# A change to a kernel

A Trainium2 kernel in Tile. Each change is traced through the code before it is run; then its result is given, and at the end why.

## The inputs

From the reference program:

~~~python
D_MODEL = 1024
BATCH = 1
SEQ = 128
DEPTH = 2
DEC_BATCH = 1
DEC_SEQ = 256
PAST_LEN = 128
GRID_W = 64
N_MIXERS = 2
N_ATTN_LAYERS = (DEPTH + 1) // 2
N_GMLP_LAYERS = DEPTH // 2
N_HEADS = 16
HEAD_DIM = D_MODEL // N_HEADS
NA_ROWS = 8
NA_COLS = 16
Q_BLOCK = 128
CHUNK = 128
GMLP_WIDTH = 2 * D_MODEL
GMLP_GROUPS = 16
GMLP_GROUP_DIM = GMLP_WIDTH // GMLP_GROUPS
FFN_DIM = 2816
CONV_W = 3
EPS = 1e-6
kernel_name = 'hybrid_natten_gmlp_diffusion_step'
_drawn_inputs = setup_inputs
def setup_inputs(seed: int = 0) -> dict:
    key = jax.random.key(seed)
    ks = jax.random.split(key, 24)
    D, E, F, G = D_MODEL, GMLP_WIDTH, FFN_DIM, GMLP_GROUPS
    nrm = jax.random.normal
    return {
        'x_prompt': nrm(ks[0], (BATCH, SEQ, D), jnp.float32),
        'x_sample': nrm(ks[1], (DEC_BATCH, DEC_SEQ, D), jnp.float32),
        'cache_k': nrm(ks[2], (DEC_BATCH, N_ATTN_LAYERS, N_HEADS, PAST_LEN, HEAD_DIM), jnp.float32),
        'cache_v': nrm(ks[3], (DEC_BATCH, N_ATTN_LAYERS, N_HEADS, PAST_LEN, HEAD_DIM), jnp.float32),
        'c': nrm(ks[4], (DEC_BATCH, D), jnp.float32),
        'c_ctx': nrm(ks[5], (D,), jnp.float32),
        'w_ada': nrm(ks[6], (DEPTH, D, 6 * D), jnp.float32) * D ** -0.5,
        'b_ada': nrm(ks[7], (DEPTH, 6 * D), jnp.float32) * 0.01,
        'norm_mix_g': 1.0 + 0.02 * nrm(ks[8], (DEPTH, D), jnp.float32),
        'norm_ffn_g': 1.0 + 0.02 * nrm(ks[9], (DEPTH, D), jnp.float32),
        'norm_final_g': 1.0 + 0.02 * nrm(ks[10], (D,), jnp.float32),
        'w_qkv': nrm(ks[11], (N_ATTN_LAYERS, D, 3 * D), jnp.float32) * D ** -0.5,
        'w_attn_out': nrm(ks[12], (N_ATTN_LAYERS, D, D), jnp.float32) * D ** -0.5,
        'rpb': 0.2 * nrm(ks[13], (N_ATTN_LAYERS, N_HEADS, 2 * NA_ROWS - 1, 2 * NA_COLS - 1), jnp.float32),
        'w_gmlp_in': nrm(ks[14], (N_GMLP_LAYERS, D, 2 * E), jnp.float32) * D ** -0.5,
        'g_gmlp_v': 1.0 + 0.02 * nrm(ks[15], (N_GMLP_LAYERS, E), jnp.float32),
        'w_spatial': nrm(ks[16], (N_GMLP_LAYERS, G, CHUNK, CHUNK), jnp.float32) * CHUNK ** -0.5,
        'b_spatial': 1.0 + 0.01 * nrm(ks[17], (N_GMLP_LAYERS, G, CHUNK), jnp.float32),
        'w_gmlp_out': nrm(ks[18], (N_GMLP_LAYERS, E, D), jnp.float32) * E ** -0.5,
        'w_ffn_up': nrm(ks[19], (DEPTH, D, 2 * F), jnp.float32) * D ** -0.5,
        'w_ffn_conv': nrm(ks[20], (DEPTH, CONV_W, 2 * F), jnp.float32) * CONV_W ** -0.5,
        'b_ffn_conv': 0.01 * nrm(ks[21], (DEPTH, 2 * F), jnp.float32),
        'w_ffn_down': nrm(ks[22], (DEPTH, F, D), jnp.float32) * F ** -0.5,
    }
def setup_inputs(seed=0):
    import zlib
    import numpy as np
    out = dict(_drawn_inputs(seed))
    spreads = {}
    factors = {'norm_mix_g': 3.261,
     'norm_ffn_g': 2.982,
     'norm_final_g': 24.02,
     'rpb': 22.872,
     'g_gmlp_v': 186.898,
     'b_spatial': 200.0,
     'b_ffn_conv': 7.213,
     'cache_k': 8.0,
     'cache_v': 8.0}
    for name, (base, spread) in spreads.items():
        noise = np.random.default_rng([zlib.crc32(name.encode()), seed]).standard_normal(out[name].shape)
        drawn = base * np.exp(spread * noise) if base else spread * noise
        out[name] = __import__('jax').numpy.asarray(drawn.astype(out[name].dtype))
    for name, factor in factors.items():
        out[name] = (out[name] * factor).astype(out[name].dtype)
    return out
~~~

## The kernel

This version passes the check below.

~~~python
from contextlib import ExitStack
import concourse.bass as bass
import concourse.tile as tile
from concourse import mybir
from concourse.masks import make_identity
from concourse._compat import with_exitstack
F32 = mybir.dt.float32
F32R = mybir.dt.float32r
BF16 = mybir.dt.bfloat16
AF = mybir.ActivationFunctionType
ALU = mybir.AluOpType
AX = mybir.AxisListType
P = 128
D = 1024
KD = D // P
NPR = 128
NSA = 256
NT = NPR + NSA
GROUPS = ((0, 0, NPR), (1, NPR, NT))
HD = 64
NPAIR = 8
E2 = 2048
NG = 16
FF = 2816
KF = FF // P
EPS = 1e-6
FAR = 1e30
SM, CM, GM, SF, CF, GF = range(6)
O_MIXG, O_FFNG, O_FIN, O_GV, O_CW, O_CB = 0, 16, 32, 40, 56, 320
NPRM = 408
ADA_BUFS = 4
@with_exitstack
def backbone(ctx: ExitStack, tc: tile.TileContext, x_in, cond_in, condr_in, b_ada_in, prm_in,
             ckT_in, cv_in, wsT_in, bs_in, rpb_in, w_ada, w_ada0, w_adaT, w_qk, w_v, w_o, w_gu, w_gv,
             w_gout, w_up, w_down, y_out, skT_out, sv_out):
    nc = tc.nc
    PSUM = bass.MemoryType.PSUM
    cst = ctx.enter_context(tc.tile_pool(name="cst", bufs=1))
    stg = ctx.enter_context(tc.tile_pool(name="stg", bufs=3))
    whp = ctx.enter_context(tc.tile_pool(name="whp", bufs=5))
    wlp = ctx.enter_context(tc.tile_pool(name="wlp", bufs=5))
    adp = ctx.enter_context(tc.tile_pool(name="adp", bufs=ADA_BUFS))
    hp = ctx.enter_context(tc.tile_pool(name="hp", bufs=1))
    tmp = ctx.enter_context(tc.tile_pool(name="tmp", bufs=1))
    ps_mm = ctx.enter_context(tc.tile_pool(name="ps_mm", bufs=3, space=PSUM))
    ps_sc = ctx.enter_context(tc.tile_pool(name="ps_sc", bufs=2, space=PSUM))
    ps_ta = ctx.enter_context(tc.tile_pool(name="ps_ta", bufs=1, space=PSUM))
    ps_tb = ctx.enter_context(tc.tile_pool(name="ps_tb", bufs=1, space=PSUM))
    ps_ad = ctx.enter_context(tc.tile_pool(name="ps_ad", bufs=1, space=PSUM))
    def bank(pool):
        return pool.tile([P, 512], F32, name="bank", tag="bank")
    written = tc.manual_schedule(engines={mybir.EngineType.PE, mybir.EngineType.Activation,
                                          mybir.EngineType.DVE, mybir.EngineType.SP})
    written.__enter__()
    xs = [wlp.tile([P, D], F32R, name="lo", tag="lo").bitcast(F32) for _ in range(3)]
    for b in range(3):
        (nc.sync, nc.scalar)[b % 2].dma_start(xs[b], x_in[b])
    x = [cst.tile([P, NT], F32, name=f"x{k}") for k in range(KD)]
    cond = cst.tile([P, KD, 2], F32, name="cond")
    nc.gpsimd.dma_start(cond, cond_in)
    b_ada = cst.tile([P, 2, 48], F32, name="b_ada")
    nc.gpsimd.dma_start(b_ada, b_ada_in)
    prm = cst.tile([P, NPRM], F32, name="prm")
    nc.gpsimd.dma_start(prm, prm_in)
    zero = cst.tile([P, 1], F32, name="zero")
    nc.vector.memset(zero, 0.0)
    nc.scalar.activation(zero, zero, AF.Silu)
    fill = cst.tile([P, 512], BF16, name="fill")
    nc.vector.memset(fill, 1.0)
    cond_s = cst.tile([P, KD, 32], F32, name="cond_s")
    nc.vector.memset(cond_s, 0.0)
    ident = cst.tile([P, P], F32, name="ident")
    make_identity(nc, ident)
    ones = cst.tile([P, P], F32, name="ones")
    nc.vector.memset(ones, 1.0)
    mhalf = cst.tile([P, 4], F32, name="mhalf")
    nc.vector.memset(mhalf, -0.5)
    def col(o):
        return prm[:, o:o + 1]
    def load(src, ahead=0):
        a, b = src.shape[1], src.shape[2]
        n = a * b
        st = stg.tile([P, 1024], F32, name="st", tag="st")
        hi = whp.tile([P, 1024], F32R, name="hi", tag="hi")
        nc.sync.dma_start(st[:, :n].rearrange("p (a b) -> p a b", b=b), src)
        lo = wlp.tile([P, 1024], F32R, name="lo", tag="lo")
        with tc.high_priority(ahead):
            nc.scalar.copy(hi[:, :n], st[:, :n])
            nc.vector.tensor_tensor(lo[:, :n], st[:, :n], hi[:, :n].bitcast(F32), ALU.subtract)
        return (hi[:, :n].rearrange("p (a b) -> p a b", b=b),
                lo[:, :n].rearrange("p (a b) -> p a b", b=b))
    def mac(out, a, b, start, stop):
        nc.tensor.matmul(out, a[0], b[0], start=start, stop=False)
        nc.tensor.matmul(out, a[0], b[1], start=False, stop=False)
        nc.tensor.matmul(out, a[1], b[0], start=False, stop=stop)
    def split(hi, lo, src):
        nc.scalar.copy(hi, src)
        nc.vector.tensor_tensor(lo, src, hi.bitcast(F32), ALU.subtract)
    mods = [cst.tile([P, 6, KD, 2], F32, name=f"mod{l}") for l in range(2)]
    def gain(l, pc, ks):
        g = (O_MIXG if pc == CM else O_FFNG) + 8 * l
        n = ks.stop - ks.start
        nc.vector.scalar_tensor_tensor(
            mods[l][:, pc, ks], mods[l][:, pc, ks], 1.0,
            prm[:, g + ks.start:g + ks.stop].unsqueeze(2).to_broadcast([P, n, 2]),
            ALU.add, ALU.mult)
    def ada_load(f, late=False):
        w = []
        for hf in range(2):
            st = adp.tile([P, D], F32, name="adw", tag="adw")
            if late:
                nc.vector.memset(st[:, 0:1], 0.0)
            w.append(st.rearrange("p (a b) -> p a b", b=256))
            nc.sync.dma_start(w[hf], w_ada0[f, hf])
        return w
    def ada_products(w):
        pa = bank(ps_ad)
        for kk in range(4):
            for hf in range(2):
                for q in range(2):
                    j = 2 * hf + q
                    nc.tensor.matmul(pa[32 * j:32 * j + 32, 0:P], cond_s[:, 4 * hf + kk, :],
                                     w[hf][:, kk, P * q:P * q + P], start=(kk == 0),
                                     stop=(kk == 3), tile_position=(0, 32 * j))
        sb = tmp.tile([P, 256], F32, name="ada_sb", tag="ada_sb")
        nc.scalar.copy(sb[:, :P], pa[:, :P])
        return sb
    def ada_turned(f, sb, tp):
        nc.tensor.transpose(tp[:, :P], sb[:, :P], ident)
        t = tp[:, :P].rearrange("p (h q r) -> p h q r", h=2, r=32)
        m = mods[0][:, 0:2, f]
        nc.vector.tensor_tensor(m, t[:, 0, :, 0:2],
                                b_ada[:, 0, 0:16].rearrange("p (q k) -> p q k", q=2)[:, :, f]
                                .unsqueeze(2).to_broadcast([P, 2, 2]), ALU.add)
        nc.vector.tensor_tensor(m, m, t[:, 1, :, 0:2], ALU.add)
        gain(0, CM, slice(f, f + 1))
    class Ada:
        def __init__(self):
            order = [(0, GM), (0, SF), (0, CF)]
            self.todo = [(l, pc, k) for l, pc in order for k in range(KD)]
            self.ready = []
            self.pa = self.done = None
        def load(self, n):
            for _ in range(n):
                if len(self.ready) == ADA_BUFS or not self.todo:
                    return
                l, pc, k = self.todo.pop(0)
                t = adp.tile([P, D], F32, name="adw", tag="adw")
                nc.sync.dma_start(t, w_ada[k * P:(k + 1) * P, (pc - GM) * D:(pc - GM + 1) * D])
                self.ready.append((l, pc, k, t))
        def run(self, n):
            for _ in range(n):
                if not self.ready:
                    self.load(1)
                self.one(*self.ready.pop(0))
        def one(self, l, pc, k, t):
            self.flush()
            if k == 0:
                self.pa = bank(ps_ad)
            for j in range(4):
                nc.tensor.matmul(self.pa[32 * j:32 * j + 32, 0:256], cond_s[:, k, :],
                                 t[:, 256 * j:256 * j + 256], start=(k == 0),
                                 stop=(k == KD - 1), tile_position=(0, 32 * j))
            if k == KD - 1:
                sb = tmp.tile([P, 256], F32, name="ada_sb", tag="ada_sb")
                nc.scalar.copy(sb, self.pa[:, 0:256])
                self.done = (l, pc, sb)
        def flush(self):
            if self.done is None:
                return
            l, pc, sb = self.done
            self.done = None
            tp = bank(ps_tb)
            for b in range(2):
                nc.tensor.transpose(tp[:, b * P:(b + 1) * P], sb[:, b * P:(b + 1) * P], ident)
            m = mods[l][:, pc]
            nc.vector.tensor_tensor(
                m.rearrange("p (j b) c -> p j b c", b=2),
                tp[:, 0:256].rearrange("p (b j r) -> p j b r", b=2, r=32)[:, :, :, 0:2],
                b_ada[:, l, pc * 8:pc * 8 + 8].rearrange("p (j b) -> p j b", b=2)
                .unsqueeze(3).to_broadcast([P, 4, 2, 2]), ALU.add)
            if pc == CF:
                gain(l, pc, slice(0, KD))
    ada = Ada()
    class AdaV:
        def __init__(self):
            self.cs = self.junk = None
            def both(l, p, q):
                return [(l, pc, k) for k in range(KD) for pc in (p, q)]
            def one(l, p):
                return [(l, p, k) for k in range(KD)]
            self.todo = (both(1, SM, CM)[:8]
                         + [t for k in range(KD) for t in ((0, GF, k), both(1, SM, CM)[8 + k])]
                         + one(1, GM) + both(1, SF, CF) + one(1, GF))
        def start(self, pool):
            self.cs = [pool.tile([P, D], F32, name=f"cs{c}") for c in range(2)]
            self.junk = pool.tile([P, D], BF16, name="junk")
            for c in range(2):
                nc.sync.dma_start(self.cs[c], condr_in[c:c + 1, :].partition_broadcast(P))
                nc.scalar.activation(self.cs[c], self.cs[c], AF.Silu)
        def run(self, n):
            for _ in range(n):
                l, pc, k = self.todo.pop(0)
                t = adp.tile([P, D], F32, name="adw", tag="adw")
                nc.sync.dma_start(t, w_adaT[l, pc, k])
                m = mods[l][:, pc, k]
                for c in range(2):
                    tc.keep_in_program_order(nc.vector.tensor_tensor_reduce(
                        self.junk, t, self.cs[c], 1.0, 0.0, ALU.mult, ALU.add, m[:, c:c + 1]))
                nc.vector.tensor_scalar(m, m, b_ada[:, l, pc * 8 + k:pc * 8 + k + 1], None, ALU.add)
                if pc in (CM, CF):
                    gain(l, pc, slice(k, k + 1))
    ada_v = AdaV()
    def mod(l, pc, k, c):
        return mods[l][:, pc, k, c:c + 1]
    sq = {}
    def square(k, tag="t384", apart=True):
        sq["last"] = None
        if k == 0:
            sq["acc"] = tmp.tile([P, NT], F32, name="sqacc", tag="sqacc")
            nc.scalar.activation(sq["acc"], x[k], AF.Square)
            return
        t = tmp.tile([P, NT], F32, name="t384", tag=tag, bufs=2 if tag == "t384" else 1)
        nc.scalar.activation(t, x[k], AF.Square)
        if k < KD - 1 or not apart:
            nc.vector.tensor_tensor(sq["acc"], sq["acc"], t, ALU.add)
        else:
            sq["last"] = t
    def sums(pin=False, between=None):
        ss = bank(ps_tb)
        srcs = [src for src in (sq["acc"], sq["last"]) if src is not None]
        for i, src in enumerate(srcs):
            if i and between is not None:
                between()
            for b in range(3):
                mm = nc.tensor.matmul(ss[:, 2 * b:2 * b + 2], src[:, b * P:(b + 1) * P], ones[:, 0:2],
                                 start=(i == 0 and b == 0), stop=(i == len(srcs) - 1 and b == 2))
                if pin:
                    tc.keep_in_program_order(mm)
        return ss
    def inverse(ss):
        v = tmp.tile([P, 4], F32, name="rv", tag="rv", bufs=2)
        return rsqrt(ss[:, 0:6].rearrange("p (b c) -> p b c", c=2)[:, :, 0], v[:, 0:3], 1.0 / D)
    def rms():
        return spread(inverse(sums()))
    def spread(r):
        R = bank(ps_tb)
        for b in range(3):
            mm = nc.tensor.matmul(R[:, b * P:(b + 1) * P], r[:, b:b + 1].to_broadcast([P, P]), ident,
                                  start=True, stop=True)
        return R
    def rsqrt(src, v, scale):
        n = v.shape[1]
        nc.vector.tensor_scalar(v, src, scale, EPS, ALU.mult, ALU.add)
        y = tmp.tile([P, 4], F32, name="ry", tag="ry", bufs=2)[:, :n]
        nc.gpsimd.tensor_tensor(y, v, mhalf[:, :n], ALU.pow)
        t = tmp.tile([P, 4], F32, name="rt", tag="rt", bufs=2)[:, :n]
        nc.vector.tensor_tensor(t, y, y, ALU.mult)
        nc.vector.scalar_tensor_tensor(t, t, -0.5, v, ALU.mult, ALU.mult)
        r = tmp.tile([P, 4], F32, name="rr", tag="rr", bufs=2)[:, :n]
        nc.vector.scalar_tensor_tensor(r, t, 1.5, y, ALU.add, ALU.mult)
        return r
    hhi = hp.tile([P, KD, NT + 2], F32R, name="hhi")
    hlo = hp.tile([P, KD, NT + 2], F32R, name="hlo")
    def modulated(l, shift, scale, k, R):
        u = tmp.tile([P, NT], F32, name="t384", tag="t384", bufs=2)
        for c, a, b in GROUPS:
            nc.vector.scalar_tensor_tensor(u[:, a:b], x[k][:, a:b], mod(l, scale, k, c),
                                           R[:, a:b], ALU.mult, ALU.mult)
            nc.scalar.activation(hhi[:, k, a:b], u[:, a:b], AF.Identity,
                                 bias=mod(l, shift, k, c))
            nc.vector.scalar_tensor_tensor(hlo[:, k, a:b], u[:, a:b], mod(l, shift, k, c),
                                           hhi[:, k, a:b].bitcast(F32),
                                           ALU.add, ALU.subtract)
    def early(nxt, k):
        l, shift, scale = nxt
        split(hhi[:, k, NT:], hlo[:, k, NT:], mods[l][:, shift, k])
        for c, a, b in GROUPS:
            g = mod(l, scale, k, c)
            nc.scalar.activation(hhi[:, k, a:b], x[k][:, a:b], AF.Copy, scale=g)
            nc.vector.scalar_tensor_tensor(hlo[:, k, a:b], x[k][:, a:b], g,
                                           hhi[:, k, a:b].bitcast(F32), ALU.mult, ALU.subtract)
    def norm_first(nxt, units):
        w = [load(u) for u in units]
        Rp = rms()
        R = tmp.tile([P, NT], F32, name="R0", tag="R0")
        nc.scalar.copy(R, Rp[:, :NT])
        ps = [bank(q) for q in (ps_mm, ps_mm, ps_sc, ps_ta)[:len(w)]]
        for k in range(KD):
            for wi, p in zip(w, ps):
                mac(p[:, :NT + 2], wsel(wi, k, slice(0, P)), h(k, slice(0, NT + 2)),
                    k == 0, k == KD - 1)
        for k in range(KD):
            modulated(*nxt, k, R)
        return ps, R
    def late(ps, R, wkp):
        t = wkp.tile([P, NT], F32, name="lt", tag="lt")
        c = wkp.tile([P, 2], F32, name="lc", tag="lc")
        nc.vector.tensor_tensor(t, ps[:, :NT], R, ALU.mult)
        nc.vector.tensor_copy(c, ps[:, NT:NT + 2])
        return t, c
    def h(k, s=slice(0, NT)):
        return hhi[:, k, s], hlo[:, k, s]
    def residual(l, gate, m, ps, nxt=None):
        for c, a, b in GROUPS:
            nc.vector.scalar_tensor_tensor(x[m][:, a:b], ps[:, a:b], mod(l, gate, m, c),
                                           x[m][:, a:b], ALU.mult, ALU.add)
        square(m, apart=nxt is None)
        if nxt is not None:
            early(nxt, m)
        if l == 1 and gate == GF:
            nc.scalar.activation(x[m], x[m], AF.Copy, scale=col(O_FIN + m))
    def wsel(w, k, s):
        return w[0][:, k, s], w[1][:, k, s]
    def attention(pool, wkp):
        mask = pool.tile([P, 64], F32, name="mask")
        nc.gpsimd.memset(mask, 0.0)
        for rr in range(2):
            mk = mask[64 * rr:64 * rr + 64]
            nc.gpsimd.affine_select(out=mk[:, 0:48], in_=mk[:, 0:48], pattern=[[1, 48]],
                                    compare_op=ALU.is_ge, fill=FAR, base=8,
                                    channel_multiplier=-1)
            nc.gpsimd.affine_select(out=mk[:, 16:64], in_=mk[:, 16:64], pattern=[[-1, 48]],
                                    compare_op=ALU.is_ge, fill=FAR, base=7 - 16,
                                    channel_multiplier=1)
        V = pool.tile([P, 3, D], F32, name="V")
        cv = pool.tile([P, D], F32, name="cv")
        ohi = [pool.tile([P, NT], F32R, name=f"ohi{t}") for t in range(NPAIR)]
        olo = [pool.tile([P, NT], F32R, name=f"olo{t}") for t in range(NPAIR)]
        acc = [bank(q) for q in (ps_mm, ps_mm, ps_mm, ps_sc, ps_sc, ps_ta)]
        idle = bank(ps_ad)
        def busy(n, o):
            for _ in range(n):
                nc.tensor.matmul(o, fill[:, 0:P], fill, start=True, stop=True)
        def v_load(k):
            st = stg.tile([P, 1024], F32, name="st", tag="st")
            nc.sync.dma_start(st, w_v[k])
            return st
        def v_high(st):
            hi = whp.tile([P, 1024], F32R, name="hi", tag="hi")
            lo = wlp.tile([P, 1024], F32R, name="lo", tag="lo")
            nc.scalar.copy(hi, st)
            return st, hi, lo
        def v_low(w, a=0, b=1024):
            st, hi, lo = w
            nc.vector.tensor_tensor(lo[:, a:b], st[:, a:b], hi[:, a:b].bitcast(F32), ALU.subtract)
        def shaped(k, R, between=None):
            u = tmp.tile([P, NT], F32, name="t384", tag="t384", bufs=2)
            for c, a, b in GROUPS:
                nc.vector.scalar_tensor_tensor(u[:, a:b], x[k][:, a:b], mod(0, CM, k, c),
                                               R[:, a:b], ALU.mult, ALU.mult)
                nc.scalar.activation(hhi[:, k, a:b], u[:, a:b], AF.Identity, bias=mod(0, SM, k, c))
            if between is not None:
                between()
            for c, a, b in GROUPS:
                nc.vector.scalar_tensor_tensor(hlo[:, k, a:b], u[:, a:b], mod(0, SM, k, c),
                                               hhi[:, k, a:b].bitcast(F32), ALU.add, ALU.subtract)
        def turn_x(k, o, bs):
            for b in bs:
                nc.tensor.transpose(o[:, b * P:b * P + P], xs[b][:, k * P:k * P + P], ident)
        def copy_x(k, o):
            (nc.scalar.copy if k % 2 else nc.vector.tensor_copy)(x[k], o[:, :NT])
        aw = {0: ada_load(0)}
        st = [v_load(0)]
        busy(8, idle)
        ssq = tmp.tile([P, 4], F32, name="ssq", tag="ssq")
        junk = whp.tile([P, D], F32R, name="hi", tag="hi").bitcast(F32)
        for b in range(3):
            if b == 1:
                jv = whp.tile([P, D], F32R, name="hi", tag="hi").bitcast(F32)
                nc.vector.tensor_tensor_reduce(jv, xs[b], xs[b], 1.0, 0.0, ALU.mult, ALU.add, ssq[:, b:b + 1])
            else:
                nc.scalar.activation(junk, xs[b], AF.Square, accum_out=ssq[:, b:b + 1])
            for k in range(6):
                turn_x(k, acc[k], (b,))
            busy(1, idle)
        nc.scalar.activation(cond_s[:, :, 0:2], cond, AF.Silu)
        aw[1] = ada_load(1, True)
        st.append(v_load(1))
        r = rsqrt(ssq[:, 0:3], tmp.tile([P, 4], F32, name="rv", tag="rv", bufs=2)[:, 0:3], 1.0 / D)
        for k in range(6):
            copy_x(k, acc[k])
        busy(4, idle)
        Rp = spread(r)
        sb = ada_products(aw.pop(0))
        aw[2] = ada_load(2)
        st.append(v_load(2))
        for k in (6, 7):
            turn_x(k, acc[k - 2], range(3))
        w = v_high(st.pop(0))
        ada_turned(0, sb, acc[5][:, NT:512])
        shaped(0, Rp, lambda: v_low(w, 0, 512))
        R = tmp.tile([P, NT], F32, name="R0", tag="R0")
        nc.scalar.copy(R, Rp[:, :NT])
        for k in (6, 7):
            copy_x(k, acc[k - 2])
        v_low(w, 512, 1024)
        busy(5, acc[3])
        def v_part(k, w, parts):
            hl = [p.rearrange("p (a b) -> p a b", b=D) for p in w[1:]]
            for half, b in parts:
                mac(acc[3 * half + b], h(k, slice(b * P, (b + 1) * P)),
                    (hl[0][:, 0, 512 * half:512 * half + 512], hl[1][:, 0, 512 * half:512 * half + 512]),
                    k == 0, k == KD - 1)
        def v_out(half):
            for b in range(3):
                (nc.scalar.copy if b != 1 else nc.vector.tensor_copy)(
                    V[:, b, 512 * half:512 * half + 512], acc[3 * half + b])
        parts = [(half, b) for half in range(2) for b in range(3)]
        for k in range(KD - 1):
            if k:
                w2 = v_high(st.pop(0))
                v_low(w2)
            v_part(k, w, parts[:1])
            sb = ada_products(aw.pop(k + 1))
            if k + 3 < KD:
                aw[k + 3] = ada_load(k + 3)
                st.append(v_load(k + 3))
            v_part(k, w, parts[1:2])
            ada_turned(k + 1, sb, bank(ps_tb))
            if not k:
                w2 = v_high(st.pop(0))
            shaped(k + 1, R, None if k else lambda: v_low(w2))
            v_part(k, w, parts[2:])
            w = w2
        allm = slice(0, P)
        HS = (slice(0, HD), slice(HD, P))
        KPARTS = ((V[:, 1], 0), (cv, 256), (V[:, 2], 512))
        def weights():
            for t in range(NPAIR):
                yield w_qk[1, t]
                yield w_qk[0, t]
            yield from (w_o[m] for m in range(KD))
        coming = weights()
        staged, units = [], []
        def fetch():
            src = next(coming, None)
            if src is None:
                return
            st = stg.tile([P, 1024], F32, name="st", tag="st")
            nc.sync.dma_start(st.rearrange("p (a b) -> p a b", b=P), src)
            staged.append(st)
        def ready():
            st = staged.pop(0)
            hi = whp.tile([P, 1024], F32R, name="hi", tag="hi")
            lo = wlp.tile([P, 1024], F32R, name="lo", tag="lo")
            split(hi, lo, st)
            fetch()
            units.append(tuple(p.rearrange("p (a b) -> p a b", b=P) for p in (hi, lo)))
        def products():
            w, p = units.pop(0), bank(ps_mm)
            for k in range(KD):
                mac(p[:, :NT], wsel(w, k, allm), h(k), k == 0, k == KD - 1)
            return p
        def cache(t):
            kT = wkp.tile([P, 512], F32, name="kT", tag="kT", bufs=1)
            nc.sync.dma_start(kT[:, 256:384], ckT_in[:, t, :])
            return kT
        def keys(t, kT, p):
            nc.scalar.copy(kT[:, 0:256], p[:, 0:256])
            nc.scalar.copy(kT[:, 384:512], p[:, 256:384])
            nc.gpsimd.dma_start(skT_out[:, t, :], kT[:, 0:NPR])
            k = [wkp.tile([P, 512], F32R, name=n, tag=n) for n in ("khi", "klo")]
            split(*k, kT)
            return k
        def queries(p):
            q = [wkp.tile([P, NT], F32R, name=n, tag=n) for n in ("qhi", "qlo")]
            s = -HD ** -0.5
            nc.scalar.activation(q[0], p[:, :NT], AF.Copy, scale=s)
            nc.vector.scalar_tensor_tensor(q[1], p[:, :NT], s, q[0].bitcast(F32), ALU.mult, ALU.subtract)
            return q
        bt = pool.tile([P, 2, 5, P], F32, name="bt")
        nc.gpsimd.memset(bt[:, :, 1], 0.0)
        nc.gpsimd.memset(bt[:, :, 3], 0.0)
        def bias_load(t):
            btr = wkp.tile([P, 2, 219], F32, name="btr", tag="btr", bufs=1)
            for rr in range(2):
                nc.sync.dma_start(
                    btr[64 * rr:64 * rr + 64],
                    bass.AP(rpb_in.tensor, rpb_in.offset + 2 * t * 465 + (5 - rr) * 31 - 48,
                            [[1, 64], [465, 2], [1, 219]]))
            return btr
        def bias(btr):
            for hh in range(2):
                v = btr[:, hh]
                slots = bass.AP(v.tensor, v.offset, [v.ap[0], (62, 3), (31, 2), (1, 64)])
                nc.vector.tensor_tensor(
                    bt[:, hh, 0::2].rearrange("p g (j c) -> p g j c", j=2),
                    mask.unsqueeze(1).unsqueeze(1).to_broadcast([P, 3, 2, 64]),
                    slots[:, :, :, ::-1], ALU.subtract)
        def scores(b, q, k, sc):
            for cols, qs, ks in ((slice(0, NT), NPR + b * P, slice(NPR, 512)),
                                 (slice(NT, 512), 0, slice(0, NPR)))[:2 - b]:
                for i, (qp, kp) in enumerate(((0, 0), (0, 1), (1, 0))):
                    for hh in range(2):
                        nc.tensor.matmul(sc[hh][:, cols], q[qp][HS[hh], qs:qs + P], k[kp][HS[hh], ks],
                                         start=i == 0, stop=i == 2)
        def exps(b, sc, pr, pc):
            st = wkp.tile([P, 3, 4], F32, name="st", tag="st", bufs=4)
            for hh in range(2):
                nc.vector.tensor_tensor_reduce(
                    sc[hh][:, :NT], sc[hh][:, :NT],
                    bt[:, hh, 2 - 2 * b:5 - 2 * b].rearrange("p g c -> p (g c)"),
                    1.0, 3e38, ALU.add, ALU.min, st[:, 0, hh:hh + 1])
            todo = [(pr[hh][:, b], sc[hh][:, :NT]) for hh in range(2)]
            if b == 0:
                for hh in range(2):
                    nc.vector.tensor_reduce(st[:, 0, 2 + hh:3 + hh], sc[hh][:, NT:512], AX.X, ALU.min)
                    todo.append((pc[hh], sc[hh][:, NT:512]))
            for i, (dst, src) in enumerate(todo):
                nc.scalar.activation(dst, src, AF.Exp, bias=st[:, 0, i:i + 1], scale=-1.0,
                                     accum_out=st[:, 1, i:i + 1])
            return st, [dst for dst, _ in todo]
        def normalized(st, ps):
            nc.vector.reciprocal(st[:, 2, :len(ps)], st[:, 1, :len(ps)])
            for i, p in enumerate(ps):
                nc.vector.tensor_scalar(p, p, st[:, 2, i:i + 1], None, ALU.mult)
        def turn(pr, pc):
            ta, tb = bank(ps_ta), bank(ps_tb)
            for g in range(3):
                for b in range(2):
                    o = g * 256 + b * P
                    nc.tensor.transpose((ta[:, o:o + P] if g < 2 else tb[:, o - 512:o - 512 + P]),
                                        pr[:, b, g * P:g * P + P], ident)
            nc.tensor.transpose(tb[:, 256:384], pc, ident)
            return ta, tb
        def turned(hh, two):
            pT = wkp.tile([P, 896], F32, name="pT", tag=f"pT{hh}", bufs=1)
            nc.scalar.copy(pT[:, 0:512], two[0])
            nc.scalar.copy(pT[:, 512:896], two[1][:, :384])
            return pT
        def values(t, pT, pool=ps_mm):
            pv = bank(pool)
            def part(hh, cols, vv, o, n, start, stop):
                nc.tensor.matmul(pv[64 * hh:64 * hh + 64, cols], vv[:, P * t + 64 * hh:P * t + 64 * hh + 64],
                                 pT[hh][:, o:o + n], start=start, stop=stop, tile_position=(0, 64 * hh))
            for i, (vv, o) in enumerate(KPARTS):
                for hh in range(2):
                    part(hh, slice(NPR, NT), vv, o, 256, i == 0, i == 2)
            for hh in range(2):
                part(hh, slice(0, NPR), V[:, 0], 768, 128, True, True)
            split(ohi[t], olo[t], pv[:, :NT])
        for _ in range(3):
            fetch()
        kT, btr = cache(0), bias_load(0)
        nc.sync.dma_start(cv, cv_in)
        ada.load(3)
        ready()
        v_part(KD - 1, w, parts[:3])
        v_out(0)
        v_part(KD - 1, w, parts[3:])
        ready()
        v_out(1)
        nc.gpsimd.dma_start(sv_out, V[:, 0, :])
        p = products()
        K = keys(0, kT, p)
        p = products()
        ready()
        bias(btr)
        Q = queries(p)
        old = None
        for t in range(NPAIR):
            last = t == NPAIR - 1
            pr = [wkp.tile([P, 2, NT], F32, name="pr", tag="pr", bufs=4) for _ in range(2)]
            pc = [wkp.tile([P, NPR], F32, name="pc", tag="pc", bufs=4) for _ in range(2)]
            sc = [bank(ps_sc) for _ in range(2)]
            scores(0, Q, K, sc)
            if not last:
                kT, btr = cache(t + 1), bias_load(t + 1)
            e = exps(0, sc, pr, pc)
            if old is not None:
                two = turn(*old[0])
            normalized(*e)
            if old is not None:
                pT = [turned(0, two)]
            if not last:
                p = products()
            ready()
            sc = [bank(ps_mm if last else ps_sc) for _ in range(2)]
            scores(1, Q, K, sc)
            if last:
                ada.run(3)
            else:
                K = keys(t + 1, kT, p)
            e = exps(1, sc, pr, pc)
            if old is not None:
                pT.append(turned(1, turn(*old[1])))
            normalized(*e)
            if not last:
                p = products()
                ready()
                bias(btr)
                Q = queries(p)
                if old is not None:
                    values(t - 1, pT)
                ada.run(3)
                ada.load(3)
                old = [(pr[hh], pc[hh]) for hh in range(2)]
        out = {}
        def output(m, ks, pool=None):
            if m not in out:
                out[m] = (units.pop(0), bank(pool))
            for k in ks:
                mac(out[m][1][:, :NT], wsel(out[m][0], k, allm), (ohi[k], olo[k]), k == 0, k == KD - 1)
        output(0, range(6), ps_mm)
        ready()
        values(6, pT, ps_sc)
        output(1, range(6), ps_sc)
        ready()
        pT = [turned(0, turn(pr[0], pc[0]))]
        output(0, (6,))
        output(1, (6,))
        pT.append(turned(1, turn(pr[1], pc[1])))
        output(2, range(7), ps_mm)
        ready()
        values(7, pT)
        output(3, range(7), ps_sc)
        ada.flush()
        for m in range(4):
            output(m, (7,))
            residual(0, GM, m, out[m][1], (0, SF, CF))
            if m == 1:
                ready()
        written.__exit__(None, None, None)
        for m in range(4, KD):
            output(m, range(KD), ps_mm if m % 2 else ps_sc)
            if m < KD - 2:
                ready()
            residual(0, GM, m, out[m][1], (0, SF, CF))
    def conv(l, i, ps, wkp, tag):
        t = wkp.tile([P, NT], F32, name=tag, tag=tag)
        cw = [col(O_CW + (l * 3 + j) * 44 + i) for j in range(3)]
        nc.scalar.activation(t, ps[:, :NT], AF.Identity, bias=col(O_CB + l * 44 + i), scale=cw[1])
        for _, a, b in GROUPS:
            nc.vector.scalar_tensor_tensor(t[:, a + 1:b], ps[:, a:b - 1], cw[0], t[:, a + 1:b],
                                           ALU.mult, ALU.add)
            nc.vector.scalar_tensor_tensor(t[:, a:b - 1], ps[:, a + 1:b], cw[2], t[:, a:b - 1],
                                           ALU.mult, ALU.add)
        return t
    def ffn(l, pool, wkp, fill):
        ahi = [pool.tile([P, NT], F32R, name=f"ahi{i}") for i in range(KF)]
        alo = [pool.tile([P, NT], F32R, name=f"alo{i}") for i in range(KF)]
        allm = slice(0, P)
        def gate(i, pg, pv):
            g = conv(l, i, pg, wkp, "cg")
            v = conv(l, KF + i, pv, wkp, "cv")
            nc.scalar.activation(g, g, AF.Silu)
            nc.vector.tensor_tensor(g, g, v, ALU.mult)
            nc.scalar.copy(ahi[i], g)
            nc.vector.tensor_tensor(alo[i], g, ahi[i].bitcast(F32), ALU.subtract)
        order = [j for i in range(KF) for j in (i, KF + i)]
        ps, R = norm_first((l, SF, CF), [w_up[l, j] for j in order[:4]])
        def joined(p):
            t, c = late(p, R, wkp)
            for i, a, b in GROUPS:
                nc.scalar.activation(t[:, a:b], t[:, a:b], AF.Identity, bias=c[:, i:i + 1])
            return t
        for i in range(2):
            gate(i, joined(ps[2 * i]), joined(ps[2 * i + 1]))
        for n, j in enumerate(order[4:], 4):
            i = n // 2
            w = load(w_up[l, j], 50)
            ps.append(bank(ps_mm if i % 2 == 0 else ps_sc))
            for k in range(KD):
                mac(ps[n][:, :NT], wsel(w, k, allm), h(k), k == 0, k == KD - 1)
            if n % 2:
                gate(i, ps[n - 1], ps[n])
                if fill and 5 <= i < 21 and i % 2:
                    ada_v.run(1)
        for m in range(KD):
            ada_v.run(2 if fill else 1)
            ps = bank(ps_mm if m % 2 else ps_sc)
            for k0, kn in ((0, 8), (8, 8), (16, 6)):
                w = load(w_down[l, m, :, k0:k0 + kn, :])
                for kk in range(kn):
                    k = k0 + kk
                    mac(ps[:, :NT], wsel(w, kk, allm), (ahi[k], alo[k]), k == 0, k == KF - 1)
            residual(l, GF, m, ps, (1, SM, CM) if l == 0 else None)
    def gmlp(pool, wkp):
        vn = [pool.tile([P, 3, 512], F32, name="vn", tag="q", bufs=5) for _ in range(4)]
        bst = pool.tile([P, 3, 4, 6], F32, name="bst")
        mv = pool.tile([P, 3, 2], F32, name="mv")
        mhi = [pool.tile([P, NT], F32R, name=f"mhi{g}") for g in range(NG)]
        mlo = []
        ps, R = norm_first((1, SM, CM), [w_gu[g] for g in range(4)])
        us = []
        for g in range(4):
            t, c = late(ps[g], R, wkp)
            u = pool.tile([P, NT], F32, name=f"u{g}")
            for i, a, b in GROUPS:
                nc.scalar.activation(u[:, a:b], t[:, a:b], AF.Gelu_apprx_tanh, bias=c[:, i:i + 1])
            us.append(u)
        for q in range(4):
            acc = [bank(ps_mm) for _ in range(3)]
            for s in range(4):
                w = load(w_gv[q, s])
                for kk in range(2):
                    k = 2 * s + kk
                    for b in range(3):
                        mac(acc[b], h(k, slice(b * P, (b + 1) * P)), wsel(w, kk, slice(0, 512)),
                            k == 0, k == KD - 1)
            ada_v.run(3)
            for b in range(3):
                d = vn[q][:, b, :]
                nc.scalar.activation(d, acc[b], AF.Gelu_apprx_tanh)
                nc.vector.bn_stats(bst[:, b, q, :], d)
        for b in range(3):
            nc.vector.bn_aggr(mv[:, b, :], bst[:, b])
        rstd = rsqrt(mv[:, :, 1], tmp.tile([P, 4], F32, name="rv", tag="rv", bufs=2)[:, 0:3], 1.0)
        for q in range(4):
            for b in range(3):
                d = vn[q][:, b, :]
                nc.vector.tensor_scalar(d, d, mv[:, b, 0:1], rstd[:, b:b + 1],
                                        ALU.subtract, ALU.mult)
        allm = slice(0, P)
        def u_part(g):
            w = load(w_gu[g])
            pu = bank(ps_mm)
            for k in range(KD):
                mac(pu[:, :NT], wsel(w, k, allm), h(k), k == 0, k == KD - 1)
            u = wkp.tile([P, NT], F32, name="u", tag="u", bufs=2)
            nc.scalar.activation(u, pu[:, :NT], AF.Gelu_apprx_tanh)
            us.append(u)
        u_part(4)
        for g in range(NG):
            if g % 2 == 0:
                ws = wkp.tile([P, 2, P], F32, name="ws", tag="ws")
                nc.sync.dma_start(ws, wsT_in[:, g:g + 2, :])
                bs = wkp.tile([P, 2, P], F32, name="bs", tag="bs")
                nc.sync.dma_start(bs, bs_in[g:g + 2, :].partition_broadcast(P))
            u = us[g]
            pm = bank(ps_sc)
            for b in range(3):
                nc.tensor.matmul(pm[:, b * P:b * P + P], vn[g // 4][:, b, (g % 4) * P:(g % 4) * P + P],
                                 ws[:, g % 2, :], start=True, stop=True)
            m = wkp.tile([P, 3, P], F32, name="m", tag="m")
            nc.vector.scalar_tensor_tensor(
                m, pm[:, :NT].rearrange("p (b c) -> p b c", c=P), col(O_GV + g),
                bs[:, g % 2, :].unsqueeze(1).to_broadcast([P, 3, P]), ALU.mult, ALU.add)
            m2 = m.rearrange("p b c -> p (b c)")
            nc.vector.tensor_tensor(m2, m2, u, ALU.mult)
            if g % 4 == 0:
                lo4 = pool.tile([P, 4, NT], F32R, name="mlo", tag="q", bufs=5)
            mlo.append(lo4[:, g % 4, :])
            split(mhi[g], mlo[g], m2)
            if 4 < g + 1 < NG:
                u_part(g + 1)
            if g > 3 and g % 2:
                ada_v.run(1)
        for m in range(KD):
            if m < 6:
                ada_v.run(1)
            ps = bank(ps_mm if m % 2 else ps_sc)
            for k0 in (0, 8):
                w = load(w_gout[m, :, k0:k0 + 8, :])
                for kk in range(KD):
                    k = k0 + kk
                    mac(ps[:, :NT], wsel(w, kk, allm), (mhi[k], mlo[k]), k == 0, k == NG - 1)
            residual(1, GM, m, ps, (1, SF, CF))
    with tc.tile_pool(name="att", bufs=1) as pool, tc.tile_pool(name="attw", bufs=2) as wkp:
        attention(pool, wkp)
    csp = ctx.enter_context(tc.tile_pool(name="cs", bufs=1))
    ada_v.start(csp)
    with tc.tile_pool(name="ffn0", bufs=1) as pool, tc.tile_pool(name="ffn0w", bufs=2) as wkp:
        ffn(0, pool, wkp, True)
    with tc.tile_pool(name="gm", bufs=1) as pool, tc.tile_pool(name="gmw", bufs=2) as wkp:
        gmlp(pool, wkp)
    with tc.tile_pool(name="ffn1", bufs=1) as pool, tc.tile_pool(name="ffn1w", bufs=2) as wkp:
        ffn(1, pool, wkp, False)
    with tc.tile_pool(name="fin", bufs=1) as pool:
        turned = [[bank(q) for q in two] for two in ((ps_ta, ps_ad), (ps_sc, ps_sc), (ps_mm, ps_mm))]
        def turn(ks):
            for k in ks:
                for b in range(3):
                    o = (k % 4) * P
                    tc.keep_in_program_order(nc.tensor.transpose(
                        turned[b][k // 4][:, o:o + P], x[k][:, b * P:(b + 1) * P], ident))
        r = inverse(sums(True, lambda: turn(range(3))))
        turn(range(3, KD))
        for b in range(3):
            for half in range(2):
                y = pool.tile([P, 512], F32, name=f"y{b}{half}")
                if half:
                    nc.scalar.activation(y, turned[b][half], AF.Copy, scale=r[:, b:b + 1])
                else:
                    nc.vector.tensor_scalar(y, turned[b][half], r[:, b:b + 1], None, ALU.mult)
                (nc.sync, nc.scalar)[half].dma_start(y_out[b, :, 512 * half:512 * half + 512], y)
def _layout(inp):
    import numpy as np
    A = {n: np.asarray(a) for n, a in inp.items()}
    def feat(a):
        a = a.reshape(a.shape[:-1] + (a.shape[-1] // P, P))
        return np.moveaxis(a, -1, 0)
    xx = np.concatenate([A["x_prompt"][0], A["x_sample"][0]], axis=0)
    cond = feat(np.stack([A["c_ctx"], A["c"][0]])).transpose(0, 2, 1)
    prm = np.concatenate([
        feat(A["norm_mix_g"]).reshape(P, -1), feat(A["norm_ffn_g"]).reshape(P, -1),
        feat(A["norm_final_g"]), feat(A["g_gmlp_v"][0]),
        feat(A["w_ffn_conv"]).reshape(P, -1), feat(A["b_ffn_conv"]).reshape(P, -1)], axis=1)
    ckT = A["cache_k"][0, 0].reshape(NPAIR, 2, P, HD).transpose(1, 3, 0, 2).reshape(P, NPAIR, P)
    cv = A["cache_v"][0, 0].transpose(1, 0, 2).reshape(P, D)
    wsT = A["w_spatial"][0].transpose(2, 0, 1)
    def units(w):
        k, m = w.shape
        return w.reshape(k // P, P, m // P, P).transpose(2, 1, 0, 3)
    w_qkv, w_gin, w_ada = A["w_qkv"][0], A["w_gmlp_in"][0], A["w_ada"]
    w_ada0 = w_ada[0, :, :2 * D].reshape(2, 4, P, 2, KD, P).transpose(4, 0, 2, 1, 3, 5)
    w_adaT = w_ada.reshape(2, D, 6, KD, P).transpose(0, 2, 3, 4, 1)
    return {
        "x": xx.reshape(3, P, D), "cond": cond, "condr": np.stack([A["c_ctx"], A["c"][0]]),
        "b_ada": feat(A["b_ada"]), "prm": prm, "ckT": ckT, "cv": cv,
        "wsT": wsT, "bs": A["b_spatial"][0], "rpb": A["rpb"][0, :, :, ::-1], "w_ada": w_ada[0, :, 2 * D:5 * D],
        "w_ada0": w_ada0.reshape(KD, 2, P, 4, 256), "w_adaT": w_adaT,
        "w_qk": units(w_qkv[:, :2 * D]).reshape(2, NPAIR, P, KD, P),
        "w_v": w_qkv[:, 2 * D:].reshape(KD, P, 2, 512),
        "w_o": units(A["w_attn_out"][0]),
        "w_gu": units(w_gin[:, :E2]),
        "w_gv": w_gin[:, E2:].reshape(4, 2, P, 4, 512).transpose(3, 0, 2, 1, 4),
        "w_gout": units(A["w_gmlp_out"][0]),
        "w_up": np.stack([units(w) for w in A["w_ffn_up"]]),
        "w_down": np.stack([units(w) for w in A["w_ffn_down"]]),
    }
_OUTS = (("y", (3, P, D)), ("skT", (P, NPAIR, NPR)), ("sv", (P, D)))
def kernel(**inputs):
    import numpy as np
    import concourse.bacc as bacc
    from concourse.bass_utils import run_bass_kernel_spmd
    nc = bacc.Bacc("TRN2", target_bir_lowering=False, num_devices=1)
    arrays, args = {}, []
    for name, a in _layout(inputs).items():
        a = np.ascontiguousarray(a)
        arrays[f"in_{name}"] = a
        args.append(nc.dram_tensor(f"in_{name}", a.shape, mybir.dt.from_np(a.dtype),
                                   kind="ExternalInput").ap())
    for name, shape in _OUTS:
        args.append(nc.dram_tensor(f"out_{name}", shape, F32, kind="ExternalOutput").ap())
    with tile.TileContext(nc) as tc:
        backbone(tc, *args)
    r = run_bass_kernel_spmd(nc, [arrays], core_ids=[0]).results[0]
    y = r["out_y"].reshape(NT, D)
    sk = r["out_skT"].reshape(2, HD, NPAIR, NPR).transpose(2, 0, 3, 1).reshape(1, 1, 16, NPR, HD)
    sv = r["out_sv"].reshape(NPR, 16, HD).transpose(1, 0, 2).reshape(1, 1, 16, NPR, HD)
    return (np.ascontiguousarray(y[:NPR])[None], np.ascontiguousarray(y[NPR:])[None],
            np.ascontiguousarray(sk), np.ascontiguousarray(sv))
~~~

## The check

Each version is built for the chip and then run in the instruction-level simulator with its race detector on. The run must end, and the outputs must be finite and agree with the reference within bounds. A version can fail by a data race, a semaphore race, a deadlock, NaN or inf, wrong values, a read of memory that it has not written, or a refusal by the build. The simulator fills memory that was never written with NaN and refuses most reads of bytes that still belong to an earlier tile. Tile gives a tile its slot at its first write; tiles of one tag take their slots in the order in which the code first writes them, while other ready work may be reordered; a deadlock over slots is found when the kernel is built.

## Change 1, to the kernel above

~~~diff
--- before.py
+++ after.py
@@ -332,8 +332,10 @@
         def busy(n, o):
             for _ in range(n):
                 nc.tensor.matmul(o, fill[:, 0:P], fill, start=True, stop=True)
-        def v_load(k):
+        def v_load(k, late=False):
             st = stg.tile([P, 1024], F32, name="st", tag="st")
+            if late:
+                nc.vector.memset(st[:, 0:1], 0.0)
             nc.sync.dma_start(st, w_v[k])
             return st
         def v_high(st):
@@ -361,7 +363,6 @@
         def copy_x(k, o):
             (nc.scalar.copy if k % 2 else nc.vector.tensor_copy)(x[k], o[:, :NT])
         aw = {0: ada_load(0)}
-        st = [v_load(0)]
         busy(8, idle)
         ssq = tmp.tile([P, 4], F32, name="ssq", tag="ssq")
         junk = whp.tile([P, D], F32R, name="hi", tag="hi").bitcast(F32)
@@ -374,28 +375,27 @@
             for k in range(6):
                 turn_x(k, acc[k], (b,))
             busy(1, idle)
+        st = [v_load(0, True)]
         nc.scalar.activation(cond_s[:, :, 0:2], cond, AF.Silu)
+        r = rsqrt(ssq[:, 0:3], tmp.tile([P, 4], F32, name="rv", tag="rv", bufs=2)[:, 0:3], 1.0 / D)
         aw[1] = ada_load(1, True)
         st.append(v_load(1))
-        r = rsqrt(ssq[:, 0:3], tmp.tile([P, 4], F32, name="rv", tag="rv", bufs=2)[:, 0:3], 1.0 / D)
-        for k in range(6):
-            copy_x(k, acc[k])
-        busy(4, idle)
-        Rp = spread(r)
+        copy_x(0, acc[0])
+        copy_x(1, acc[1])
         sb = ada_products(aw.pop(0))
         aw[2] = ada_load(2)
         st.append(v_load(2))
-        for k in (6, 7):
-            turn_x(k, acc[k - 2], range(3))
         w = v_high(st.pop(0))
+        busy(1, idle)
+        Rp = spread(r)
         ada_turned(0, sb, acc[5][:, NT:512])
         shaped(0, Rp, lambda: v_low(w, 0, 512))
         R = tmp.tile([P, NT], F32, name="R0", tag="R0")
         nc.scalar.copy(R, Rp[:, :NT])
-        for k in (6, 7):
-            copy_x(k, acc[k - 2])
         v_low(w, 512, 1024)
-        busy(5, acc[3])
+        for k in range(2, 6):
+            copy_x(k, acc[k])
+        busy(6, acc[0])
         def v_part(k, w, parts):
             hl = [p.rearrange("p (a b) -> p a b", b=D) for p in w[1:]]
             for half, b in parts:
@@ -421,7 +421,12 @@
             if not k:
                 w2 = v_high(st.pop(0))
             shaped(k + 1, R, None if k else lambda: v_low(w2))
-            v_part(k, w, parts[2:])
+            v_part(k, w, parts[2:4])
+            if k < 2:
+                o = bank(ps_tb)
+                turn_x(6 + k, o, range(3))
+                copy_x(6 + k, o)
+            v_part(k, w, parts[4:])
             w = w2
         allm = slice(0, P)
         HS = (slice(0, HD), slice(HD, P))
~~~

### Trace

1. The hunks in order:
 - `v_load` gains `late`: a DVE memset of `st[:, 0:1]` before the DMA (pool `stg`, tag `st`, 3 slots).
 - `st = [v_load(0)]` leaves its place before `busy(8, idle)`.
 - After the sum-of-squares loop, `st = [v_load(0, True)]` appears. `rsqrt` moves above `ada_load(1, True)`. The six copies shrink to `copy_x(0)` and `copy_x(1)`. `busy(4, idle)` and `spread(r)` leave this place.
 - The `turn_x` of k = 6, 7 into `acc[4]`, `acc[5]` goes. `busy(1, idle)` and `spread(r)` now stand after `ada_products(aw.pop(0))` and `v_high`.
 - The copies of k = 2..5 move after `v_low(w, 512, 1024)`. `busy(5, acc[3])` becomes `busy(6, acc[0])`.
 - The loop splits `parts[2:]` and, for k = 0 and 1, turns x blocks 6 and 7 into a `ps_tb` bank.

2. The late memset. `st` is F32 in SBUF, so DVE may write one column of it. The DMA then overwrites all 1024 columns; both are writes of one tile, and Tile orders them. Slots: st0, st1 and st2 fill three. `v_load(3)` at loop k = 0 needs st0 back. Its readers are `v_high` and the two `v_low` halves, all earlier in the code. That closes.

3. `rsqrt` moved. It reads `ssq[:, 0:3]`, written by ACT for b = 0 and 2 and by DVE for b = 1, all above it. `mhalf` is set at the start. `ada_load(1, True)` takes adw tiles 3 and 4 of 4. `ada_load(2)` takes tiles 5 and 6 and needs those of `ada_load(0)`, last read by `ada_products(aw.pop(0))`, which stands before it. Closed, as long as that product itself can run.

4. The x copies. `shaped(0)` reads `x[0]`, from `copy_x(0)`. `shaped(1)`, at loop k = 0, reads `x[1]`. Blocks 2..5 are copied before the loop, and 6 and 7 at trips 0 and 1, while `shaped(6)` runs at trip 5. Every read has its writer before it. `ada_turned(0, sb, acc[5][:, NT:512])` writes columns 384..511 of `acc[5]`, while x block 5 lies uncopied in columns 0..383. Could that start destroy the block? The Trainium skill's PSUM page says a first matmul clears bits, not data, so `copy_x(5)` still reads it intact.

5. `busy(6, acc[0])` writes `acc[0]` after `copy_x(0)` has read it; the dependency is tracked within one tile. `v_part(0, w, parts[:1])` then starts `acc[0]` anew with start at k == 0. No value leaks.

6. The `lo` slots: `xs` holds three of five in `wlp`, and units 0 and 1 take the other two. Unit 2's `lo` is first written by DVE at trip 1, `v_low(w2)`, while `xs` is still to be read by `turn_x(7, ...)` later in that trip. Is a slot free? Unit 0's `lo` is last read by `v_part(0, w, parts[4:])` at the end of trip 0, before `turn_x(7)`. With slots drawn from a free pool, that one serves. If the slot had to be that of `xs[0]`, DVE would wait for `turn_x(7)`. That transpose needs `ps_tb`, whose reader on DVE (`ada_turned(2)`) stands behind the `v_low`. This place rests on the choice of slot, so it is at most a possible fault.

7. The `ps_tb` bank, one slot: `Rp`, then the `ada_turned(1)` bank, then `o` for block 6, and so on. `Rp` is last read by `nc.scalar.copy(R, Rp[:, :NT])`, before the loop. The `ada_turned(1)` bank is read on DVE before `shaped(1)`, with nothing later needed. `o` is read by `copy_x(6, o)` at once. This order drains.

8. The `ps_ad` bank: `ps_ad` has `bufs=1`, and `bank` always uses the tag "bank", so one slot exists. `idle = bank(ps_ad)` is first written by `busy(8, idle)` and used again by `busy(1, idle)` in each of the three b trips. `ada_products` opens `pa = bank(ps_ad)`, a second tile of the same tag, first written by its matmul with kk = 0.
 Before the change the last use of `idle` was `busy(4, idle)`, above `ada_products(aw.pop(0))`. PE thus finished `idle` first, and `pa` then took the slot.

9. After the change, is any `idle` access left behind `pa`? The new lines read:
 `sb = ada_products(aw.pop(0))`
 `aw[2] = ada_load(2)`
 `st.append(v_load(2))`
 `w = v_high(st.pop(0))`
 `busy(1, idle)`
 So a matmul into `idle` stands on PE after 16 matmuls into `pa`. A tile's release depends on all of its accessors, so `idle` gives up the slot only after this last `busy(1, idle)`. `pa`'s first matmul needs that slot.

10. Could PE run the trailing `busy(1, idle)` first? The region lies between `written.__enter__()` and `written.__exit__`, with `mybir.EngineType.PE` listed in `manual_schedule`, so PE keeps the written order. The first `pa` matmul waits for the release of `idle`, the release waits for `busy(1, idle)`, and that instruction sits behind `pa` on the same queue. No other engine can break it: `idle` has no reader elsewhere, and its only accessors are PE matmuls. With one slot, there is no second place for `pa`. The cycle exists on every schedule.

11. Might it instead show as a read of another tile's bytes? That would need the slot to be given away before the last access of `idle`. The release is built from all accessors, the trailing one included, so `pa` is never granted the slot and no stale access is reached. The allocation itself gets stuck.

12. Weighing: the copies, the `st` and adw slots and the accumulator reuse close. The `lo` slot at trip 1 is only a possible trouble and comes later. The `ps_ad` cycle is certain and comes first, at the first `ada_products`. The forecast is a deadlock over a slot, which the build should report when it finds `pa` waiting on a tile whose last use lies behind it.

Verdict before the run: it deadlocks (chance of passing: 4 in 100).

### Result

The version deadlocked.

~~~text
DeadlockException: Deadlock detected!
Tile bank_240 (needed by I-241, InstMatmult from kernel.py::122) is waiting for a slot of tag 'bank' (without tag= or offset=, a tile's tag is its name) of pool 'ps_ad' (bufs=1); all of that tag's slots are held by bank_177.
Tile adw_259 (needed by I-260, InstDMACopy from kernel.py::114) is waiting for a slot of tag 'adw' (without tag= or offset=, a tile's tag is its name) of pool 'adp' (bufs=4); all of that tag's slots are held by adw_178, adw_180, adw_230, adw_233.
If the tiles on a line above must be live at the same time, raise bufs= for their tag or give some of them another tag.
  line 842, in kernel: with tile.TileContext(nc) as tc:
~~~

## Trying a fix

Steps 8 to 10 found this fault. `bank_240` is `pa` of the first `ada_products`, `bank_177` is `idle`, kept by the added `busy(1, idle)`. `adw_259` follows from it: `ada_load(2)` waits for `adw_178` or `adw_180`, whose readers are the blocked products.

~~~diff
--- before.py
+++ after.py
@@ -387,5 +387,5 @@
         st.append(v_load(2))
         w = v_high(st.pop(0))
-        busy(1, idle)
+        busy(1, acc[0])
         Rp = spread(r)
         ada_turned(0, sb, acc[5][:, NT:512])
~~~

The last use of `idle` is now in the sum-of-squares loop, so `pa` gets the one `ps_ad` slot and the products free the adw tiles. `acc[0]` is already live; its new write waits only for `copy_x(0)` on DVE, and `v_part` restarts it at k == 0. The remaining risk is the `lo` slot of step 6: unit 0's slot frees before `turn_x(7)`, so it should close. Chance of passing: 88 in 100.

The patched version passed the check.

The run confirms that the slot cycle is gone and that the check finds no second fault behind it; the patched version was not run on a chip. The patch cures the fault and keeps the filler matmul. It adds a wait on DVE: the filler's write now waits for `copy_x(0, acc[0])`, and `spread(r)` stands behind it on PE. Moving `busy(1, idle)` above `ada_products(aw.pop(0))` would also remove the cycle.

## Why change 1 failed

A tile keeps its slot until its last accessor has run, so on a queue held in written order every use of `idle` has to stand before the first write to `pa`. The rule bites here because `ps_ad` has `bufs=1` and `bank` always asks for one tag. Before the change, `busy(4, idle)` stood above `ada_products` and did no harm.

On a chip. The build stops while the instructions are being ordered, so no program exists and nothing reaches a chip.

The trace in hindsight. The forecast was right. Steps 8 to 10 decided it. Step 3 closed the adw wait "as long as that product itself can run"; it could not, and that is the message's second line. Step 12 dropped that condition when it counted the adw slots among those that close.

The possible fault of step 6, the `lo` slot at trip 1, did not arise: those lines stand unchanged in the patched version, and the build found no cycle there. Step 7's order on `ps_tb` stands there too and drained. Step 6 left the choice of slot open, which is a builder matter the code does not print.

To carry over. When a use of a tile is moved or added, check that no first write which needs that tile's slot now has to run before it, as it must when it stands earlier on an engine held in written order. With `bufs=1`, the first write to the next tile of the tag needs that slot, so one late use is enough for a deadlock; with more slots, a later tile may take another free one.
